# A change to a kernel

A Trainium2 kernel in Tile for eight cores. Each change is traced through the code before it is run; then its result is given, and at the end why.

## The inputs

From the reference program:

~~~python
D_MODEL = 1024
BATCH = 1
SEQ = 1024
DEPTH = 1
CHUNK = 64
N_META = 16
Q_BLOCK = 128
EPS = 1e-6
NEG_INF = -1e30
ROPE_BASE = 10000.0
FOX_HEADS = 8
FOX_HEAD_DIM = D_MODEL // (2 * FOX_HEADS)
FOX_WIDTH = FOX_HEADS * FOX_HEAD_DIM
MLA_HEADS = 8
MLA_NOPE_DIM = 64
MLA_ROPE_DIM = 32
MLA_V_DIM = D_MODEL // (2 * MLA_HEADS)
MLA_Q_RANK = D_MODEL // 4
MLA_KV_RANK = D_MODEL // 8
MLA_QK_DIM = MLA_NOPE_DIM + MLA_ROPE_DIM
MLA_WIDTH = MLA_HEADS * MLA_V_DIM
D_MIX = FOX_WIDTH + MLA_WIDTH
IN_SPLITS = (FOX_WIDTH, FOX_WIDTH, FOX_WIDTH, FOX_HEADS, FOX_WIDTH,
             MLA_Q_RANK, MLA_KV_RANK, MLA_ROPE_DIM, MLA_WIDTH)
D_IN = sum(IN_SPLITS)
kernel_name = "hybrid_fox_mla_parallel_heads"
_drawn_inputs = setup_float32
def setup_float32(seed: int = 0) -> dict:
    key = jax.random.key(0)
    ks = jax.random.split(key, 14)
    n = jax.random.normal
    f32 = jnp.float32
    return {
        "x": n(ks[0], (BATCH, SEQ, D_MODEL), f32),
        "meta": n(ks[1], (N_META, D_MODEL), f32),
        "norm_pre": 1.0 + 0.05 * n(ks[2], (DEPTH, D_MODEL), f32),
        "norm_post": 1.0 + 0.05 * n(ks[3], (DEPTH, D_MODEL), f32),
        "w_in": n(ks[4], (DEPTH, D_MODEL, D_IN), f32) * D_MODEL ** -0.5,
        "b_f": 2.0 + 0.5 * n(ks[5], (DEPTH, FOX_HEADS), f32),
        "q_norm": 1.0 + 0.05 * n(ks[6], (DEPTH, MLA_Q_RANK), f32),
        "w_uq": n(ks[7], (DEPTH, MLA_Q_RANK, MLA_HEADS * MLA_QK_DIM), f32) * MLA_Q_RANK ** -0.5,
        "kv_norm": 1.0 + 0.05 * n(ks[8], (DEPTH, MLA_KV_RANK), f32),
        "w_ukv": n(ks[9], (DEPTH, MLA_KV_RANK, MLA_HEADS * (MLA_NOPE_DIM + MLA_V_DIM)), f32) * MLA_KV_RANK ** -0.5,
        "w_out": n(ks[10], (DEPTH, D_MIX, D_MODEL), f32) * D_MIX ** -0.5,
    }
def setup_float32(seed=0):
    import zlib
    import numpy as np
    out = dict(_drawn_inputs(seed))
    spreads = {}
    factors = {'q_norm': 5.054, 'kv_norm': 3.14}
    for name, (base, spread) in spreads.items():
        noise = np.random.default_rng([zlib.crc32(name.encode()), seed]).standard_normal(out[name].shape)
        drawn = base * np.exp(spread * noise) if base else spread * noise
        out[name] = __import__('jax').numpy.asarray(drawn.astype(out[name].dtype))
    for name, factor in factors.items():
        out[name] = (out[name] * factor).astype(out[name].dtype)
    return out
def setup_inputs():
    return {k: jnp.asarray(v).astype(jnp.bfloat16) for k, v in setup_float32(0).items()}
~~~

## The kernel

This version passes the check below. Lines that stand in the diff are not repeated here, as marked.

~~~python
import numpy as np
import ml_dtypes
from concourse import mybir
import concourse.bass as bass
from concourse.masks import make_identity
BF = mybir.dt.bfloat16
F32 = mybir.dt.float32
A = mybir.AluOpType
AF = mybir.ActivationFunctionType
X = mybir.AxisListType.X
PSUM = bass.MemoryType.PSUM
NEG = -1e30
EPS = 1e-6
def input_shard_spec():
    return {}
def _consts():
    p = np.arange(128)
    bf = ml_dtypes.bfloat16
    triS = np.where(p[None, :] > p[:, None], NEG, 0.0)
    triT = triS.T
    mlaS = np.where((p[None, :] >= 64) & (p[:, None] < 64), NEG, 0.0)
    mlaT = mlaS.T
    upper = (p[:, None] <= p[None, :])
    group = ((p[:, None] % 32) == (p[None, :] % 32))
    metacol = (p < 16)[:, None]
    cb = np.concatenate([triS, triT, mlaS, mlaT, upper, group, metacol], axis=1).astype(bf)
    pos = np.concatenate([np.arange(1024) + 16, np.minimum(p, 15)]).astype(np.float32)
    inv = np.float32(10000.0) ** (-np.arange(0, 32, 2, dtype=np.float32) / np.float32(32))
    ang = pos[:, None] * inv[None, :].astype(np.float32)
    rope = np.concatenate([np.cos(ang), np.sin(ang)], axis=1).astype(np.float32)
    return cb, rope
def kernel(tc, ins, outs):
    nc = tc.nc
    cb_np, rope_np = _consts()
    ALL = [list(range(8))]
    x = ins["x"][0]
    w_in = ins["w_in"][0].rearrange("(k p) c -> p k c", p=128)
# ... lines 38 to 44 stand in the diff
        xTm = pool.tile([128, 8, 128], BF, name="xTm")
        g8 = pool.tile([8, 128], BF, name="g8")
        nc.sync.dma_start(out=g8[:], in_=ins["norm_pre"][0].rearrange("(k p) -> k p", p=128))
# ... lines 48 to 72 stand in the diff
        wlat = pool.tile([128, 8, 416], BF, name="wlat")
        nc.sync.dma_start(out=wlat[:], in_=w_in[:, :, 2056:2472])
        cb_d = nc.inline_tensor(cb_np)
        cb = pool.tile([128, 769], BF, name="cb")
        nc.sync.dma_start(out=cb[:], in_=cb_d[:, :])
        triS, triT, mlaS, mlaT = (cb[:, 128 * n:128 * n + 128] for n in range(4))
        bfb = pool.tile([128, 1], BF, name="bfb")
        nc.sync.dma_start(out=bfb[:], in_=ins["b_f"][0:1, bass.ds(pid, 1)].partition_broadcast(128))
        norms = pool.tile([128, 3], BF, name="norms")
        nc.sync.dma_start(out=norms[:, 0:2], in_=ins["q_norm"][0].rearrange("(k p) -> p k", p=128))
        nc.sync.dma_start(out=norms[:, 2:3], in_=ins["kv_norm"][0].rearrange("(k p) -> p k", p=128))
        rope_d = nc.inline_tensor(rope_np)
        rope_own = pool.tile([128, 32], F32, name="rope_own")
        nc.sync.dma_start(out=rope_own[:], in_=rope_d[bass.ds(pid * 128, 128), :])
        rope_meta = pool.tile([128, 32], F32, name="rope_meta")
        nc.sync.dma_start(out=rope_meta[:], in_=rope_d[1024:1152, :])
        wukv = pool.tile([128, 1024], BF, name="wukv")
        nc.sync.dma_start(out=wukv[:], in_=ins["w_ukv"][0])
        wuq = pool.tile([128, 2, 768], BF, name="wuq")
        nc.sync.dma_start(out=wuq[:], in_=ins["w_uq"][0].rearrange("(k p) c -> p k c", p=128))
        wukv_own = pool.tile([128, 128], BF, name="wukv_own")
        nc.sync.dma_start(out=wukv_own[:], in_=ins["w_ukv"][0][:, bass.ds(pid * 128, 128)])
        wout = pool.tile([128, 8, 1024], BF, name="wout")
        gpost = pool.tile([128, 256], BF, name="gpost")
        xres = pool.tile([128, 4, 256], BF, name="xres")
        def late_loads():
            for n in range(2):
                nc.sync.dma_start(out=wout[64 * n:64 * n + 64, :, :],
                                  in_=ins["w_out"][0][512 * n:512 * n + 512, :].rearrange("(r p) c -> p r c", p=64))
            xv = x.rearrange("(q t) d -> t q d", q=4)
            for g in range(4):
                nc.sync.dma_start(out=gpost[32 * g:32 * g + 32, :],
                                  in_=ins["norm_post"][0, 256 * g:256 * g + 256].partition_broadcast(32))
                nc.sync.dma_start(out=xres[32 * g:32 * g + 32, :, :],
                                  in_=xv[bass.ds(pid * 32, 32), :, 256 * g:256 * g + 256])
        eps = pool.tile([128, 1], F32, name="eps")
        nc.vector.memset(eps[:], EPS)
        onec = pool.tile([128, 1], BF, name="onec")
        nc.vector.memset(onec[:], 1.0)
        one32 = pool.tile([128, 1], F32, name="one32")
# ... lines 113 to 119 stand in the diff
        pay = pool.tile([128, 8, 322], BF, name="pay")
# ... lines 121 to 128 stand in the diff
        ones32 = pool.tile([128, 128], F32, name="ones32")
        nc.gpsimd.memset(ones32[:], 1.0)
        ones32 = ones32[:]
        mcol = {}
        for h in ("fox", "mla"):
            mcol[h] = pool.tile([128, 8, 3], F32, name=f"mcol_{h}")
            nc.gpsimd.memset(mcol[h][:], -3e38)
        kn = pool.tile([128, 8, 97], BF, name="kn")
        nc.gpsimd.memset(kn[:, :, 96:97], 1.0)
        nc.gpsimd.memset(pay[:].bitcast(F32), 0.0)
        nc.gpsimd.memset(pay[:, :, 320:321], 1.0)
        upper_t = pool.tile([128, 257], F32, name="upper_t")
        nc.gpsimd.tensor_copy(upper_t[:], cb[:, 512:769])
        upper, group, mcolmask = upper_t[:, 0:128], upper_t[:, 128:256], upper_t[:, 256:257]
        knm = pool.tile([128, 97], BF, name="knm")
        Vm = pool.tile([128, 65], BF, name="Vm")
        kTm = pool.tile([128, 128], BF, name="kTm")
        for dst in (V[:, 8, 64:65], knm[:, 96:97], Vm[:, 64:65]):
            nc.gpsimd.tensor_copy(dst, mcolmask)
        norm32 = pool.tile([128, 3], F32, name="norm32")
        nc.gpsimd.tensor_copy(norm32[:], norms[:])
        bf32 = pool.tile([128, 1], F32, name="bf32")
        nc.gpsimd.tensor_copy(bf32[:], bfb[:])
        def col(ap, n):
            return ap.rearrange("p (k o) -> p k o", o=1).broadcast_to([128, ap.shape[1], n])
        wn = pool.tile([128, 8, 193], BF, name="wn")
# ... lines 155 to 162 stand in the diff
        z = pool.tile([128, 9], F32, name="z")
        gates = pool.tile([128, 8, 128], F32, name="gates")
# ... lines 165 to 192 stand in the diff
            rstd(rr, ss[:, 0:n], 1024)
# ... lines 194 to 213 stand in the diff
        def silu(t0, n):
            gh = gE[:, t0:t0 + n, :]
            nc.gpsimd.tensor_scalar(gh, gates[:, t0:t0 + n, :], -1.0, 80.0, A.mult, A.min)
            nc.scalar.activation(gh, gh, AF.Exp)
# ... lines 218 to 231 stand in the diff
        nc.vector.scalar_tensor_tensor(nz[:], z[:], -1.0, z[:], A.mult, A.min)
        nc.scalar.activation(nz[:], nz[:], AF.Exp)
        nc.scalar.activation(nz[:], nz[:], AF.Ln, bias=one32[:])
        nc.vector.scalar_tensor_tensor(lf[:], z[:], 0.0, nz[:], A.min, A.subtract)
        nc.vector.tensor_tensor(lf[:, 0:1], lf[:, 0:1], mcolmask, A.mult)
# ... lines 237 to 257 stand in the diff
                nn = 128 * len(tiles)
                if c == 0:
                    nc.scalar.copy(kT[64:67, 512 * c:512 * c + nn], cr[0:3, 0:nn])
                else:
                    nc.vector.tensor_copy(kT[64:67, 512 * c:512 * c + nn], cr[0:3, 0:nn])
        ownG = pool.tile([128, 8, 128], BF, name="ownG")
        nc.vector.tensor_tensor(ownG[:], xT[:, :, bass.ds(dpid * 128, 128)], col(gpre[:], 128), A.mult)
        rown = pool.tile([128, 1], F32, name="rown")
# ... lines 266 to 272 stand in the diff
        def rope(dst, src, tab, nh, scl, eng=None):
            eng = eng or nc.vector
            c = tab[:, 0:16].rearrange("p (o f) -> p o f", o=1).broadcast_to([128, nh, 16])
            s = tab[:, 16:32].rearrange("p (o f) -> p o f", o=1).broadcast_to([128, nh, 16])
            tmp = rot.tile([128, nh, 64], F32, name="rp", tag=f"rp{nh}", bufs=2)
            for o, (xs, t) in enumerate((((0, 16), c), ((16, 32), s), ((0, 16), s), ((16, 32), c))):
                if scl is None:
                    eng.tensor_tensor(tmp[:, :, 16 * o:16 * o + 16], src[:, :, xs[0]:xs[1]], t, A.mult)
                else:
# ... lines 282 to 359 stand in the diff
            if h == "fox":
                return kT[0:rows, 128 * j:128 * j + 128]
            return kTm[0:rows, :] if j == 8 else e[0:rows, j, 128:256]
        def v_of(h, j):
            if h == "fox":
                return V[:, j, :]
            return Vm[:] if j == 8 else e[:, j, 256:321]
        def kspan(h, j0, j1, rows):
            if h == "fox":
# ... lines 369 to 442 stand in the diff
            nc.vector.tensor_copy(mt[:].rearrange("p s f -> p (s f)"), tp2[:, 0:256])
            em = rot.tile([128, 8, 32], BF, name="em", tag="em", bufs=2)
            with tc.collective(replica_groups=ALL, shared_outs=[em[:]], sems=1) as cc:
                (s0,) = cc.sems
                inc = cc.remote_dma_broadcast_einops(em[:], mt[:], remote_sem=s0, rearrange="R P S F -> S P R F")
# ... lines 448 to 454 stand in the diff
                                     start=(rr_ == 0), stop=(rr_ == 7), tile_position=(0, 32 * g))
# ... lines 456 to 462 stand in the diff
            t1 = rot.tile([128, 256], F32, name="t1", tag="t1", bufs=2)
            nc.vector.scalar_tensor_tensor(t1[:], yp[:, 0:256], r1[:, 0:1], gpost[:], A.mult, A.mult)
            yo = rot.tile([128, 256], BF, name="yo", tag="yo", bufs=2)
            nc.vector.tensor_tensor(yo[:], t1[:], xres[:, p, :], A.add)
            yg = rot.tile([128, 8, 256], BF, name="yg", tag="yg", bufs=2)
            with tc.collective(replica_groups=ALL, shared_outs=[yg[:]], sems=1) as cc:
                (s0,) = cc.sems
                inc = cc.remote_dma_broadcast_einops(yg[:], yo[:], remote_sem=s0, repeat="R p f -> S p R f")
                cc.wait_inc(s0, inc, acquire=[yg[:]])
# ... lines 472 to 516 stand in the diff
~~~

## The check

Each version is built for the chip and then run in the instruction-level simulator with its race detector on. The run must end, and the outputs must be finite and agree with the reference within bounds. A version can fail by a data race, a semaphore race, a deadlock, NaN or inf, wrong values, a read of memory that it has not written, or a refusal by the build. The simulator fills memory that was never written with NaN and refuses most reads of bytes that still belong to an earlier tile. Tile gives a tile its slot at its first write; tiles of one tag take their slots in the order in which the code first writes them, while other ready work may be reordered; a deadlock over slots is found when the kernel is built.

## Change 1, to the kernel above

~~~diff
--- before.py
+++ after.py
@@ -38,7 +38,8 @@
     nc.scalar.preload_act_table_set("natural_log_exp_and_others")
     with tc.tile_pool(name="sb", bufs=1) as pool, \
             tc.tile_pool(name="rot", bufs=3) as rot, \
-            tc.tile_pool(name="pp", bufs=1, space=PSUM) as pp:
+            tc.tile_pool(name="pp", bufs=1, space=PSUM) as pp, \
+            tc.manual_schedule():
         def bank(tag, bufs, dt=F32, n=512):
             return pp.tile([128, n], dt, name=tag, tag=tag, bufs=bufs)
         xT = pool.tile([128, 8, 1024], BF, name="xT")
@@ -48,25 +49,27 @@
         def load_x(t0, t1):
             nc.sync.dma_start_transpose(out=xT[:, :, 128 * t0:128 * t1], in_=x[128 * t0:128 * t1, :])
         load_x(0, 1)
-        apid = nc.scalar.partition_id()
-        dpid = nc.vector.partition_id()
-        wqk_raw = pool.tile([128, 8, 128], BF, name="wqk_raw")
-        wn_raw = pool.tile([128, 8, 193], BF, name="wn_raw")
-        def load_w(dst, off, n=64):
-            nc.scalar.dma_start(out=dst, in_=w_in[:, :, bass.ds(apid * n + off, n)])
-        load_w(wqk_raw[:, :, 0:64], 0)
-        load_w(wqk_raw[:, :, 64:128], 512)
-        load_w(wn_raw[:, :, 0:64], 1024)
-        load_w(wn_raw[:, :, 64:128], 1544)
-        load_w(wn_raw[:, :, 128:192], 2472)
-        load_w(wn_raw[:, :, 192:193], 1536, 1)
         ident_t = pool.tile([128, 128], BF, name="ident")
         make_identity(nc, ident_t[:])
         ident = ident_t[:]
-        for t in range(1, 4):
-            load_x(t, t + 1)
+        apid = nc.scalar.partition_id()
+        dpid = nc.vector.partition_id()
+        gpid = nc.gpsimd.partition_id()
+        wqk_raw = pool.tile([128, 8, 128], BF, name="wqk_raw")
+        wn_raw = pool.tile([128, 8, 193], BF, name="wn_raw")
+        def load_w(eng, i, dst, off, n=64):
+            eng.dma_start(out=dst, in_=w_in[:, :, bass.ds(i * n + off, n)])
+        load_w(nc.scalar, apid, wqk_raw[:, :, 0:64], 0)
+        load_w(nc.scalar, apid, wqk_raw[:, :, 64:128], 512)
+        load_w(nc.scalar, apid, wn_raw[:, :, 0:64], 1024)
+        load_x(1, 2)
+        load_x(2, 3)
+        load_w(nc.gpsimd, gpid, wn_raw[:, :, 192:193], 1536, 1)
+        load_w(nc.gpsimd, gpid, wn_raw[:, :, 64:128], 1544)
+        load_w(nc.gpsimd, gpid, wn_raw[:, :, 128:192], 2472)
         nc.vector.memset(xTm[:].bitcast(F32), 0.0)
         nc.sync.dma_start_transpose(out=xTm[:, :, 0:16], in_=ins["meta"][:, :])
+        load_x(3, 4)
         load_x(4, 6)
         load_x(6, 8)
         pid = nc.sync.partition_id()
@@ -113,7 +116,7 @@
         nc.vector.memset(one32[:], 1.0)
         ones9 = pool.tile([128, 9], F32, name="ones9")
         nc.vector.memset(ones9[:], 1.0)
-        gps0 = pp.tile([128, 8], BF, name="gps0", tag="C", bufs=2)
+        gps0 = pp.tile([128, 8], BF, name="gps0", tag="C", bufs=1)
         nc.tensor.transpose(gps0[:], g8[:], ident_t[0:8, 0:8])
         gpre = pool.tile([128, 8], BF, name="gpre")
         nc.vector.tensor_copy(gpre[:], gps0[:])
@@ -121,8 +124,8 @@
         qT = pool.tile([128, 1024], BF, name="qT")
         kT = pool.tile([128, 1152], BF, name="kT")
         nc.gpsimd.memset(qT[64:128, :].bitcast(F32), 0.0)
+        nc.gpsimd.memset(kT[64:128, :].bitcast(F32), 0.0)
         nc.gpsimd.memset(qT[64:67, :], 1.0)
-        nc.gpsimd.memset(kT[64:128, :].bitcast(F32), 0.0)
         nc.gpsimd.memset(kT[96:97, 0:1040], 1.0)
         V = pool.tile([128, 9, 65], BF, name="V")
         nc.gpsimd.memset(V[:, 0:8, 64:65], 1.0)
@@ -155,8 +158,14 @@
         wqk = pool.tile([128, 8, 128], BF, name="wqk")
         nc.vector.scalar_tensor_tensor(wqk[:, :, 0:64], wqk_raw[:, :, 0:64], 0.125, col(gpre[:], 64), A.mult, A.mult)
         nc.vector.tensor_tensor(wqk[:, :, 64:128], wqk_raw[:, :, 64:128], col(gpre[:], 64), A.mult)
-        for c0, c1 in ((0, 64), (64, 128), (128, 193)):
+        def fold_wn(c0, c1):
             nc.vector.tensor_tensor(wn[:, :, c0:c1], wn_raw[:, :, c0:c1], col(gpre[:], c1 - c0), A.mult)
+        junkw = pool.tile([128, 512], BF, name="junkw")
+        nc.vector.memset(junkw[:].bitcast(F32), 0.0)
+        def warm(n, w=512):
+            ps = bank("B", 2)
+            for _ in range(n):
+                nc.tensor.matmul(ps[:, 0:w], lhsT=junkw[:, 0:128], rhs=junkw[:, 0:w], start=True, stop=True)
         r = pool.tile([128, 9], F32, name="r")
         rh = pool.tile([128, 9], BF, name="rh")
         rl = pool.tile([128, 9], BF, name="rl")
@@ -165,28 +174,25 @@
         gE = pool.tile([128, 8, 128], F32, name="gE")
         gs = pool.tile([128, 8, 128], BF, name="gs")
         rbs = pool.tile([128, 1152], F32, name="rbs")
+        Ob = bank("O", 1)
+        Oall = Ob[:, 0:455].rearrange("p (s c) -> p s c", s=7)
+        ssall = Ob[:, 456:465]
         def blk(t):
             return xTm[:] if t == 8 else xT[:, :, 128 * t:128 * t + 128]
         def rstd(dst, src, n):
             nc.scalar.activation(dst, src, AF.Ln, bias=eps[:], scale=1.0 / n)
             nc.scalar.activation(dst, dst, AF.Exp, scale=-0.5)
         def project(t0, n):
-            qk = bank("A", 3)
-            nat = bank("B", 3)
-            ss = bank("C", 2)
+            qk = bank("A", 4)
+            ss = ssall[:, t0:t0 + n]
             for u in range(n):
                 src = blk(t0 + u)
                 sq = rot.tile([128, 8, 128], BF, name="sq", tag="sq", bufs=4)
-                if (t0 + u) % 3 == 2:
-                    nc.vector.tensor_tensor(sq[:], src, src, A.mult)
-                else:
-                    nc.scalar.activation(sq[:], src, AF.Square)
+                nc.scalar.activation(sq[:], src, AF.Square)
                 for k in range(8):
                     nc.tensor.matmul(qk[:, 128 * u:128 * u + 128], lhsT=wqk[:, k, :], rhs=src[:, k, :],
                                      start=(k == 0), stop=(k == 7))
-                for k in range(8):
-                    nc.tensor.matmul(nat[:, 193 * u:193 * u + 193], lhsT=src[:, k, :], rhs=wn[:, k, :],
-                                     start=(k == 0), stop=(k == 7))
+                yield
                 for k in range(8):
                     nc.tensor.matmul(ss[:, u:u + 1], lhsT=sq[:, k, :], rhs=onec[:], start=(k == 0), stop=(k == 7))
             rr = r[:, t0:t0 + n]
@@ -194,20 +200,27 @@
             nc.vector.tensor_copy(rh[:, t0:t0 + n], rr)
             nc.vector.tensor_tensor(rl[:, t0:t0 + n], rr, rh[:, t0:t0 + n], A.subtract)
             yield
-            rb = bank("C", 2)
+            nat = bank("B", 2)
+            for u in range(n):
+                src = blk(t0 + u)
+                for k in range(8):
+                    nc.tensor.matmul(nat[:, 193 * u:193 * u + 193], lhsT=src[:, k, :], rhs=wn[:, k, :],
+                                     start=(k == 0), stop=(k == 7))
+            rb = bank("C", 1)
             for u in range(n):
                 j = t0 + u
                 o = rb[:, 128 * u:128 * u + 128]
                 nc.tensor.matmul(o, lhsT=rh[:, j:j + 1].to_broadcast([128, 128]), rhs=ident, start=True, stop=False)
                 nc.tensor.matmul(o, lhsT=rl[:, j:j + 1].to_broadcast([128, 128]), rhs=ident, start=False, stop=True)
             c0, w = 128 * t0, 128 * n
-            nc.scalar.copy(rbs[:, c0:c0 + w], rb[:, 0:w])
             src = nat[:, 0:193 * n].rearrange("p (b c) -> p b c", b=n)
-            nc.vector.tensor_tensor(V[:, t0:t0 + n, 0:64], src[:, :, 0:64], col(rr, 64), A.mult)
             zz = z[:, 0:1] if t0 == 8 else z[:, 1 + t0:1 + t0 + n]
             nc.vector.tensor_tensor(zz, src[:, :, 192], rr, A.mult)
+            nc.vector.tensor_tensor(V[:, t0:t0 + n, 0:64], src[:, :, 0:64], col(rr, 64), A.mult)
             if t0 < 8:
                 nc.vector.tensor_tensor(gates[:, t0:t0 + n, :], src[:, :, 64:192], col(rr, 128), A.mult)
+            nc.scalar.copy(rbs[:, c0:c0 + w], rb[:, 0:w])
+            if t0 < 8:
                 nc.vector.tensor_tensor(qT[0:64, c0:c0 + w], qk[0:64, 0:w], rbs[0:64, c0:c0 + w], A.mult)
             nc.vector.tensor_tensor(kT[0:64, c0:c0 + w], qk[64:128, 0:w], rbs[64:128, c0:c0 + w], A.mult)
             yield
@@ -218,14 +231,32 @@
             nc.scalar.activation(gh, gh, AF.Ln, bias=one32[:])
             nc.scalar.activation(gh, gh, AF.Exp, scale=-1.0)
             nc.gpsimd.tensor_tensor(gs[:, t0:t0 + n, :], gates[:, t0:t0 + n, :], gh, A.mult)
-        prev = None
-        for t0, n in ((0, 2), (2, 2), (4, 2), (6, 2), (8, 1)):
-            cur = project(t0, n)
-            next(cur)
-            if prev is not None:
-                next(prev)
-            prev = cur
-        next(prev)
+        warm(10)
+        pr = [project(t0, n) for t0, n in ((0, 2), (2, 2), (8, 1), (4, 2), (6, 2))]
+        next(pr[0])
+        warm(3)
+        next(pr[0])
+        next(pr[0])
+        warm(2)
+        next(pr[1])
+        fold_wn(0, 64)
+        fold_wn(64, 193)
+        warm(2)
+        next(pr[0])
+        next(pr[1])
+        next(pr[2])
+        next(pr[1])
+        next(pr[2])
+        next(pr[1])
+        next(pr[3])
+        next(pr[3])
+        next(pr[2])
+        next(pr[3])
+        next(pr[4])
+        next(pr[4])
+        next(pr[3])
+        next(pr[4])
+        next(pr[4])
         nz = pool.tile([128, 9], F32, name="nz")
         lf = pool.tile([128, 9], F32, name="lf")
         nc.vector.tensor_scalar(z[:], z[:], bf32[:, 0:1], None, A.add)
@@ -237,21 +268,22 @@
         pre = pool.tile([128, 9], F32, name="pre")
         nc.vector.memset(pre[:, 0:1], 0.0)
         nc.vector.tensor_tensor_scan(pre[:, 1:9], ones9[:, 0:8], lf[:, 0:8], 0.0, A.mult, A.add)
-        cps = bank("C", 2)
-        nc.tensor.matmul(cps[:, 0:9], lhsT=upper, rhs=lf[:], start=True, stop=False)
-        nc.tensor.matmul(cps[:, 0:9], lhsT=ones32, rhs=pre[:], start=False, stop=True)
         ncum = pool.tile([128, 9], F32, name="ncum")
-        nc.vector.tensor_scalar(ncum[:], cps[:, 0:9], -1.0, None, A.mult)
-        nc.vector.tensor_tensor(ncum[:, 0:1], ncum[:, 0:1], mcolmask, A.mult)
         n3 = pool.tile([128, 9, 3], BF, name="n3")
-        for s in range(3):
-            nc.vector.tensor_copy(n3[:, :, s], ncum[:])
-            if s < 2:
-                nc.vector.tensor_tensor(ncum[:], ncum[:], n3[:, :, s], A.subtract)
+        def cum_mm():
+          cps = bank("C", 1)
+          nc.tensor.matmul(cps[:, 0:9], lhsT=upper, rhs=lf[:], start=True, stop=False)
+          nc.tensor.matmul(cps[:, 0:9], lhsT=ones32, rhs=pre[:], start=False, stop=True)
+          nc.vector.tensor_scalar(ncum[:], cps[:, 0:9], -1.0, None, A.mult)
+          nc.vector.tensor_tensor(ncum[:, 0:1], ncum[:, 0:1], mcolmask, A.mult)
+          for s in range(3):
+              nc.vector.tensor_copy(n3[:, :, s], ncum[:])
+              if s < 2:
+                  nc.vector.tensor_tensor(ncum[:], ncum[:], n3[:, :, s], A.subtract)
         def cum_rows():
             for c in range(3):
                 tiles = range(4 * c, min(9, 4 * c + 4))
-                cr = bank("C", 2)
+                cr = bank("C", 1)
                 for u, j in enumerate(tiles):
                     src = 0 if j == 8 else j + 1
                     nc.tensor.matmul(cr[0:3, 128 * u:128 * u + 128], lhsT=n3[:, src, :], rhs=ident, start=True, stop=True)
@@ -266,7 +298,6 @@
         nc.vector.tensor_copy(rown[:], r[:, bass.ds(dpid, 1)])
         metaG = pool.tile([128, 8, 128], BF, name="metaG")
         nc.gpsimd.tensor_tensor(metaG[:], xTm[:], col(gpre[:], 128), A.mult)
-        cum_rows()
         qn = pool.tile([128, 8, 96], BF, name="qn")
         rp = pool.tile([128, 8, 64], F32, name="rp")
         e = pool.tile([128, 8, 322], BF, name="e")
@@ -282,78 +313,79 @@
                     eng.scalar_tensor_tensor(tmp[:, :, 16 * o:16 * o + 16], src[:, :, xs[0]:xs[1]], scl, t, A.mult, A.mult)
             eng.tensor_tensor(dst[:, :, 0:16], tmp[:, :, 0:16], tmp[:, :, 16:32], A.subtract)
             eng.tensor_tensor(dst[:, :, 16:32], tmp[:, :, 32:48], tmp[:, :, 48:64], A.add)
-        def mla_pre():
-            lat = bank("A", 3)
+        latb = {}
+        ro, rm = rown[:], r[:, 8:9]
+        cl = pool.tile([128, 416], BF, name="cl")
+        clm = pool.tile([128, 160], BF, name="clm")
+        junk = pool.tile([128, 256], F32, name="junk")
+        s2 = pool.tile([128, 3], F32, name="s2")
+        rs2 = pool.tile([128, 3], F32, name="rs2")
+        cT = pool.tile([128, 512], BF, name="cT")
+        kr1 = pool.tile([128, 1, 32], BF, name="kr1")
+        def mla_lat():
+            lat = bank("A", 4)
             for k in range(8):
                 nc.tensor.matmul(lat[:, 0:416], lhsT=ownG[:, k, :], rhs=wlat[:, k, :], start=(k == 0), stop=(k == 7))
-            latm = bank("A", 3)
+            latm = bank("A", 4)
             for k in range(8):
                 nc.tensor.matmul(latm[:, 0:160], lhsT=metaG[:, k, :], rhs=wlat[:, k, 256:416], start=(k == 0), stop=(k == 7))
-            ro, rm = rown[:], r[:, 8:9]
-            cl = pool.tile([128, 416], BF, name="cl")
-            clm = pool.tile([128, 160], BF, name="clm")
             nc.vector.tensor_scalar(cl[:], lat[:, 0:416], ro, None, A.mult)
             nc.vector.tensor_scalar(clm[:], latm[:, 0:160], rm, None, A.mult)
-            junk = pool.tile([128, 256], F32, name="junk")
-            s2 = pool.tile([128, 3], F32, name="s2")
             nc.scalar.activation(junk[:], lat[:, 0:256], AF.Square, scale=ro, accum_out=s2[:, 0:1])
             nc.scalar.activation(junk[:, 0:128], lat[:, 256:384], AF.Square, scale=ro, accum_out=s2[:, 1:2])
             nc.scalar.activation(junk[:, 0:128], latm[:, 0:128], AF.Square, scale=rm, accum_out=s2[:, 2:3])
-            rs2 = pool.tile([128, 3], F32, name="rs2")
             rstd(rs2[:, 0:1], s2[:, 0:1], 256)
             rstd(rs2[:, 1:3], s2[:, 1:3], 128)
-            yield
-            tp = bank("B", 3, BF, 1024)
+        def mla_tp():
+            tp = bank("B", 2, BF, 1024)
             for n in range(3):
                 nc.tensor.transpose(tp[:, 128 * n:128 * n + 128], cl[:, 128 * n:128 * n + 128], ident)
             nc.tensor.transpose(tp[:, 384:512], clm[:, 0:128], ident)
-            cT = pool.tile([128, 512], BF, name="cT")
             nc.vector.tensor_scalar(cT[:, 0:128], tp[:, 0:128], norm32[:, 0:1], None, A.mult)
             nc.vector.tensor_scalar(cT[:, 128:256], tp[:, 128:256], norm32[:, 1:2], None, A.mult)
             nc.vector.tensor_scalar(cT[:, 256:512], tp[:, 256:512], norm32[:, 2:3], None, A.mult)
-            kr1 = pool.tile([128, 1, 32], BF, name="kr1")
             rope(kr1[:], cl[:, 384:416].rearrange("p (o f) -> p o f", o=1), rope_own[:], 1, None, nc.gpsimd)
             nc.gpsimd.tensor_copy(kn[:, :, 64:96], kr1[:].broadcast_to([128, 8, 32]))
             rope(knm[:, 64:96].rearrange("p (o f) -> p o f", o=1), clm[:, 128:160].rearrange("p (o f) -> p o f", o=1),
                  rope_meta[:], 1, None, nc.gpsimd)
-            yield
-            kvm = bank("C", 2)
+        def mla_q(n):
+            qp = bank("A", 4)
+            for k in range(2):
+                nc.tensor.matmul(qp[:, 0:384], lhsT=cT[:, 128 * k:128 * k + 128], rhs=wuq[:, k, 384 * n:384 * n + 384],
+                                 start=(k == 0), stop=(k == 1))
+            v = qp[:, 0:384].rearrange("p (h c) -> p h c", h=4)
+            nc.scalar.activation(qn[:, 4 * n:4 * n + 4, 0:64], v[:, :, 0:64], AF.Copy, scale=rs2[:, 0:1])
+            rope(qn[:, 4 * n:4 * n + 4, 64:96], v[:, :, 64:96], rope_own[:], 4, rs2[:, 0:1])
+        def mla_kv(n):
+            kvp = bank("A", 4)
+            nc.tensor.matmul(kvp[:], lhsT=cT[:, 256:384], rhs=wukv[:, 512 * n:512 * n + 512], start=True, stop=True)
+            v = kvp[:].rearrange("p (h c) -> p h c", h=4)
+            nc.vector.tensor_scalar(kn[:, 4 * n:4 * n + 4, 0:64], v[:, :, 0:64], rs2[:, 1:2], None, A.mult)
+            nc.scalar.activation(pay[:, 4 * n:4 * n + 4, 256:320], v[:, :, 64:128], AF.Copy, scale=rs2[:, 1:2])
+        def mla_kvm():
+            kvm = bank("C", 1)
             nc.tensor.matmul(kvm[:, 0:128], lhsT=cT[:, 384:512], rhs=wukv_own[:], start=True, stop=True)
-            for n in range(2):
-                kvp = bank("A", 3)
-                nc.tensor.matmul(kvp[:], lhsT=cT[:, 256:384], rhs=wukv[:, 512 * n:512 * n + 512], start=True, stop=True)
-                v = kvp[:].rearrange("p (h c) -> p h c", h=4)
-                nc.vector.tensor_scalar(kn[:, 4 * n:4 * n + 4, 0:64], v[:, :, 0:64], rs2[:, 1:2], None, A.mult)
-                nc.scalar.activation(pay[:, 4 * n:4 * n + 4, 256:320], v[:, :, 64:128], AF.Copy, scale=rs2[:, 1:2])
             nc.scalar.activation(knm[:, 0:64], kvm[:, 0:64], AF.Copy, scale=rs2[:, 2:3])
             nc.scalar.activation(Vm[:, 0:64], kvm[:, 64:128], AF.Copy, scale=rs2[:, 2:3])
-            yield
-            for n in range(2):
-                qp = bank("A", 3)
-                for k in range(2):
-                    nc.tensor.matmul(qp[:, 0:384], lhsT=cT[:, 128 * k:128 * k + 128], rhs=wuq[:, k, 384 * n:384 * n + 384],
-                                     start=(k == 0), stop=(k == 1))
-                v = qp[:, 0:384].rearrange("p (h c) -> p h c", h=4)
-                nc.scalar.activation(qn[:, 4 * n:4 * n + 4, 0:64], v[:, :, 0:64], AF.Copy, scale=rs2[:, 0:1])
-                rope(qn[:, 4 * n:4 * n + 4, 64:96], v[:, :, 64:96], rope_own[:], 4, rs2[:, 0:1])
-            yield
-            tk = bank("B", 3, BF, 1024)
+        def mla_tk():
+            tk = bank("B", 2, BF, 1024)
             for hh in range(8):
                 nc.tensor.transpose(tk[0:97, 128 * hh:128 * hh + 128], kn[:, hh, :], ident)
             nc.scalar.copy(pay[0:97, :, 128:256], tk[0:97, :].rearrange("p (h c) -> p h c", h=8))
-            tm = bank("B", 3, BF, 1024)
+        def mla_tm():
+            tm = bank("C", 1, BF, 1024)
             nc.tensor.transpose(tm[0:97, 0:128], knm[:], ident)
-            nc.vector.tensor_copy(kTm[0:97, :], tm[0:97, 0:128])
-            yield
-            tq = bank("B", 3, BF, 1024)
+            nc.scalar.copy(kTm[0:97, :], tm[0:97, 0:128])
+        def mla_tq():
+            tq = bank("B", 2, BF, 1024)
             for hh in range(8):
                 nc.tensor.transpose(tq[0:96, 128 * hh:128 * hh + 128], qn[:, hh, :], ident)
             nc.vector.tensor_copy(pay[0:96, :, 0:128], tq[0:96, :].rearrange("p (h c) -> p h c", h=8))
+        def mla_send():
             with tc.collective(replica_groups=ALL, shared_outs=[e[:]], sems=1) as cc:
                 (s0,) = cc.sems
                 inc = cc.remote_dma_broadcast_einops(e[:], pay[:], remote_sem=s0, rearrange="R P S F -> S P R F")
                 cc.wait_inc(s0, inc, acquire=[e[:]])
-            yield
         def q_of(h, i, rows):
             return qT[0:rows, 128 * i:128 * i + 128] if h == "fox" else e[0:rows, i, 0:128]
         def k_of(h, j, rows):
@@ -369,74 +401,77 @@
                 return kT[0:rows, 128 * j0:128 * j1].rearrange("p (j c) -> p j c", c=128)
             return e[0:rows, j0:j1, 128:256]
         def max_meta(h):
-            rows = 67 if h == "fox" else 96
-            ps = bank("C", 2)
+            ps = bank("B", 2)
             for i in range(8):
-                nc.tensor.matmul(ps[:, 16 * i:16 * i + 16], lhsT=q_of(h, i, rows), rhs=k_of(h, 8, rows)[:, 0:16],
+                nc.tensor.matmul(ps[:, 16 * i:16 * i + 16], lhsT=q_of(h, i, 128), rhs=k_of(h, 8, 128)[:, 0:16],
                                  start=True, stop=True)
             nc.vector.tensor_reduce(mcol[h][:, :, 2], ps[:, 0:128].rearrange("p (i c) -> p i c", i=8), axis=X, op=A.max)
         def max_block(h, i):
-            rows = 67 if h == "fox" else 96
             for c in range(i // 4 + 1):
                 j0, j1 = 4 * c, min(i + 1, 4 * c + 4)
                 n = 128 * (j1 - j0)
-                ps = bank("B", 3)
+                ps = bank("B", 2)
                 last = j1 == i + 1
-                nc.tensor.matmul(ps[:, 0:n], lhsT=q_of(h, i, rows), rhs=kspan(h, j0, j1, rows), start=True, stop=not last)
+                nc.tensor.matmul(ps[:, 0:n], lhsT=q_of(h, i, 128), rhs=kspan(h, j0, j1, 128), start=True, stop=not last)
                 if last:
                     nc.tensor.matmul(ps[:, n - 128:n], lhsT=ident, rhs=triS if h == "fox" else mlaS, start=False, stop=True)
                 nc.vector.tensor_reduce(mcol[h][:, i, c:c + 1], ps[:, 0:n], axis=X, op=A.max)
+            if i % 4 == 3:
+                half = i // 4
+                m1 = rot.tile([128, 4], F32, name="m1", tag="m1")
+                nc.vector.tensor_reduce(m1[:], mcol[h][:, 4 * half:4 * half + 4, :], axis=X, op=A.max)
+                mb = rot.tile([128, 4], BF, name="mb", tag="mb")
+                nc.vector.tensor_scalar(mb[:], m1[:], -1.0, None, A.mult)
+                mbs[h, half] = mb
+        mbs = {}
         def max_rows(h, half):
-            m1 = rot.tile([128, 4], F32, name="m1", tag="m1")
-            nc.vector.tensor_reduce(m1[:], mcol[h][:, 4 * half:4 * half + 4, :], axis=X, op=A.max)
-            mb = rot.tile([128, 4], BF, name="mb", tag="mb")
-            nc.vector.tensor_scalar(mb[:], m1[:], -1.0, None, A.mult)
-            ps = bank("C", 2)
+            mb = mbs[h, half]
+            ps = bank("C", 1)
             for u in range(4):
                 nc.tensor.matmul(ps[:, 128 * u:128 * u + 128], lhsT=mb[:, u:u + 1].to_broadcast([128, 128]), rhs=ident,
                                  start=True, stop=True)
             if h == "fox":
-                nc.vector.tensor_copy(qT[96:97, 512 * half:512 * half + 512], ps[96:97, :])
+                nc.scalar.copy(qT[96:97, 512 * half:512 * half + 512], ps[96:97, :])
             else:
-                nc.vector.tensor_copy(e[96:97, 4 * half:4 * half + 4, 0:128], ps[96:97, :].rearrange("p (j c) -> p j c", c=128))
+                nc.scalar.copy(e[96:97, 4 * half:4 * half + 4, 0:128], ps[96:97, :].rearrange("p (j c) -> p j c", c=128))
         mix = pool.tile([128, 8, 128], BF, name="mix")
-        def soft(h, i):
-            tiles = [8] + list(range(i + 1))
-            groups = [tiles[n:n + 4] for n in range(0, len(tiles), 4)]
-            pend = []
-            O = bank("C", 2)
-            def pv(item):
-                P, grp = item
-                for u, j in enumerate(grp):
-                    nc.tensor.matmul(O[:, 0:65], lhsT=P[:, 128 * u:128 * u + 128], rhs=v_of(h, j),
-                                     start=(j == 8), stop=(j == i))
-            for grp in groups:
-                ps = bank("A", 3)
-                for u, j in enumerate(grp):
-                    o = ps[:, 128 * u:128 * u + 128]
-                    diag = j == i
-                    nc.tensor.matmul(o, lhsT=k_of(h, j, 97), rhs=q_of(h, i, 97), start=True, stop=not diag)
-                    if diag:
-                        nc.tensor.matmul(o, lhsT=ident, rhs=triT if h == "fox" else mlaT, start=False, stop=True)
-                P = rot.tile([128, 512], BF, name="P", tag="P", bufs=4)
-                n = 128 * len(grp)
-                nc.scalar.activation(P[:, 0:n], ps[:, 0:n], AF.Exp, scale=1.0 if h == "fox" else 96.0 ** -0.5)
-                pend.append((P, grp))
-                if len(pend) > 1:
-                    yield
-                    pv(pend.pop(0))
-            yield
-            pv(pend.pop(0))
+        Obank = {}
+        pend = []
+        def finish_block(h, i):
+            O = Obank.pop((h, i))
             rc = rot.tile([128, 1], F32, name="rc", tag="rc")
             nc.vector.reciprocal(rc[:], O[:, 64:65])
             o0 = 0 if h == "fox" else 64
             nc.vector.scalar_tensor_tensor(mix[:, i, o0:o0 + 64], O[:, 0:64], rc[:, 0:1], gs[:, i, o0:o0 + 64], A.mult, A.mult)
-        def run(g):
-            for _ in g:
-                pass
+        def flush():
+            P, grp = pend.pop(0)
+            for u, (h, i, j) in enumerate(grp):
+                if j == 8:
+                    Obank[h, i] = Oall[:, (i + (8 if h == "mla" else 0)) % 7, :]
+                nc.tensor.matmul(Obank[h, i], lhsT=P[:, 128 * u:128 * u + 128], rhs=v_of(h, j),
+                                 start=(j == 8), stop=(j == i))
+                if j == i:
+                    finish_block(h, i)
+        def soft_group(grp):
+            ps = bank("A", 4)
+            for u, (h, i, j) in enumerate(grp):
+                o = ps[:, 128 * u:128 * u + 128]
+                diag = j == i
+                nc.tensor.matmul(o, lhsT=k_of(h, j, 128), rhs=q_of(h, i, 128), start=True, stop=not diag)
+                if diag:
+                    nc.tensor.matmul(o, lhsT=ident, rhs=triT if h == "fox" else mlaT, start=False, stop=True)
+            P = rot.tile([128, 512], BF, name="P", tag="P", bufs=4)
+            n = 128 * len(grp)
+            nc.scalar.activation(P[:, 0:n], ps[:, 0:n], AF.Exp, scale=1.0 if grp[0][0] == "fox" else 96.0 ** -0.5)
+            pend.append((P, grp))
+            if len(pend) > 2:
+                flush()
+        def groups(h, i0, i1):
+            tiles = [(h, i, j) for i in range(i0, i1) for j in [8] + list(range(i + 1))]
+            return [tiles[n:n + 4] for n in range(0, len(tiles), 4)]
         yw = outs[0][0]
         def piece(p):
-            tp2 = bank("B", 3, BF, 1024)
+            tp2 = bank("B", 2, BF, 1024)
             for u in range(2):
                 nc.tensor.transpose(tp2[:, 128 * u:128 * u + 128], mix[:, 2 * p + u, :], ident)
             mt = rot.tile([128, 8, 32], BF, name="mt", tag="mt", bufs=2)
@@ -448,7 +483,7 @@
                 cc.wait_inc(s0, inc, acquire=[em[:]])
             return em
         def outproj(p, em):
-            yp = bank("A", 3)
+            yp = bank("A", 4)
             for rr_ in range(8):
                 for g in range(4):
                     nc.tensor.matmul(yp[32 * g:32 * g + 32, 0:256], lhsT=em[:, rr_, :], rhs=wout[:, rr_, 256 * g:256 * g + 256],
@@ -456,7 +491,7 @@
             js = rot.tile([128, 256], F32, name="js", tag="js", bufs=2)
             s1 = rot.tile([128, 1], F32, name="s1", tag="s1", bufs=2)
             nc.scalar.activation(js[:], yp[:, 0:256], AF.Square, accum_out=s1[:])
-            gps = bank("C", 2)
+            gps = bank("C", 1)
             nc.tensor.matmul(gps[:, 0:1], lhsT=group, rhs=s1[:], start=True, stop=True)
             r1 = rot.tile([128, 1], F32, name="r1", tag="r1", bufs=2)
             rstd(r1[:], gps[:, 0:1], 1024)
@@ -472,45 +507,64 @@
             for g in range(4):
                 dst = yw[256 * p:256 * p + 256, 256 * g:256 * g + 256].rearrange("(r t) f -> t r f", r=8)
                 nc.sync.dma_start(out=dst, in_=yg[32 * g:32 * g + 32, :, :])
-        pre_steps = mla_pre()
+        mla_lat()
+        cum_mm()
+        mla_tp()
+        cum_rows()
+        mla_q(0)
+        mla_q(1)
+        max_meta("fox")
+        max_block("fox", 0)
+        max_block("fox", 1)
+        mla_kvm()
+        mla_kv(0)
+        mla_kv(1)
+        max_block("fox", 2)
+        mla_tq()
+        max_block("fox", 3)
+        mla_tk()
+        mla_tm()
+        max_block("fox", 4)
+        mla_send()
+        late_loads()
+        max_rows("fox", 0)
         silu(0, 4)
-        max_meta("fox")
-        for i in range(4):
+        fg = groups("fox", 0, 4)
+        for n, i in enumerate((5, 6, 7)):
+            soft_group(fg[n])
             max_block("fox", i)
-            if i == 1:
-                next(pre_steps)
-        max_rows("fox", 0)
-        next(pre_steps)
         silu(4, 4)
-        for i in range(4):
-            max_block("fox", 4 + i)
-            run(soft("fox", i))
-            next(pre_steps)
-        late_loads()
+        for g in fg[3:]:
+            soft_group(g)
         max_rows("fox", 1)
-        for i in range(4):
-            run(soft("fox", 4 + i))
-            if i == 3:
+        fg = groups("fox", 4, 8)
+        for n, g in enumerate(fg):
+            soft_group(g)
+            if n == 3:
                 max_meta("mla")
-                max_block("mla", 0)
-                max_block("mla", 1)
-        max_block("mla", 2)
-        max_block("mla", 3)
+            if n > 3 and n - 4 < 4:
+                max_block("mla", n - 4)
         max_rows("mla", 0)
+        mg = groups("mla", 0, 4)
+        for n, g in enumerate(mg):
+            soft_group(g)
+            if n < 4:
+                max_block("mla", 4 + n)
+        max_rows("mla", 1)
         ems = {}
-        for i in range(4):
-            max_block("mla", 4 + i)
-            run(soft("mla", i))
-            if i % 2:
-                ems[i // 2] = piece(i // 2)
-            if i == 3:
+        mg = groups("mla", 4, 8)
+        for n, g in enumerate(mg):
+            soft_group(g)
+            if n == 2:
+                ems[0] = piece(0)
+                ems[1] = piece(1)
+            if n == 4:
                 outproj(0, ems[0])
-        max_rows("mla", 1)
-        for i in range(4, 8):
-            run(soft("mla", i))
-            if i == 5:
-                ems[2] = piece(2)
+            if n == 6:
                 outproj(1, ems[1])
+        while pend:
+            flush()
+        ems[2] = piece(2)
         ems[3] = piece(3)
         outproj(2, ems[2])
         outproj(3, ems[3])
~~~

### Trace

1. Hunks in order.
 - The scope gains `tc.manual_schedule()`. Weight loads move to the scalar and gpsimd queues, and the `load_x` order changes.
 - Tag C goes to one buffer (`gps0`).
 - The `qT`/`kT` memsets swap order.
 - `fold_wn`, `junkw` and `warm` (tag B) are new. `Ob` (tag O) holds `Oall` and `ssall`.
 - `project` gets a yield per `u`, `qk` on A with 4 buffers, and `nat` in the last stage on B with 2. Its driver is unrolled.
 - `cum_mm` becomes a function, and `mla_pre` is split into functions.
 - The max and score matmuls contract over 128 rows instead of 67, 96 or 97.
 - `max_block` produces `mb`. The softmax becomes `soft_group`/`flush`, with O slots in one bank.
 - The final order is rewritten.

2. PSUM space: does it fit? Tags are A 4, B 2, C 1, O 1. Each is a 2 KiB bank, so 8 banks, which is exactly what the Trainium skill gives per partition. The BF tiles of 1024 columns are also 2 KiB. It fits.

3. Does the generator driver reach every stage, in an order that works?
 - For n=2 the stops are: after qk u=0, after qk u=1, after `rl`, after the `kT` write. That is four `next` calls. For n=1 it is three.
 - pr[0] is called 3 times, then once after `fold_wn`: 4. pr[1] has 4 calls, pr[2] has 3, pr[3] has 4, pr[4] has 4. All stages run.
 - The first `nat` matmul reads `wn` in pr[0]'s fourth call. `fold_wn(0, 64)` and `fold_wn(64, 193)` stand before it, so `wn` is complete.

4. Can a slot wait on a later instruction, now that code order is engine order?
 - A: pr[0] to pr[3] take four banks. pr[4]'s qk needs pr[0]'s bank, whose last reader is the `kT` product in the fourth pr[0] call, already written earlier.
 - B: each `warm` tile and each `nat` ends inside its own call.
 - C: `gps0`, `rb`, `cps`, `cr`, `kvm`, `tm`, the `max_rows` tile and the outproj `gps` each end in their own function before the next opens.
 - `sq` has 4 buffers with about two alive. `P` has 4; `if len(pend) > 2: flush()` leaves at most three alive.
 - `mb` has three rot buffers for four tiles. The fourth, for mla half 1, comes after `max_rows("fox", 0)` has used the first.
 - Every wait points backward, so no cycle appears.

5. Do groups sharing bank O clear one another's bits?
 - The `ss` column takes eight consecutive matmuls, with `start` at k=0, and nothing else in bank O falls between them. Columns 456 to 464 lie past 455.
 - In `flush`, block i runs from j=8 to j=i before block i+1 starts, because `groups` lists tiles in that order. A later `start` clears only the bits of finished sums, and data stays, as the PSUM page of the Trainium skill states.
 - `finish_block` reads on VectorE while TensorE goes on to another slot of the same bank. Both lie in the one tile `Ob`, whose accesses by different engines Tile orders by bank. Slot (i + 8) % 7 repeats only after its reader.
 - No collision or lost sum follows.

6. Are `mix` and the row-96 values ready when used?
 - mla blocks 0 to 3 make 14 tiles, so 4 groups with two pending at the end. The next loop flushes those at n=0 and n=1, and `piece(0)` and `piece(1)` run at n=2.
 - `piece(2)` and `piece(3)` follow `while pend: flush()`.
 - fox 4 to 7 make 30 tiles, so 8 groups. `max_meta("mla")` runs at n=3, and `max_block("mla", 0..3)` at n=4 to 7. `max_rows("mla", 0)` follows, then mla scores.
 - The order is sound.

7. New rows for fox: who writes rows 67 to 127 of `qT` and `kT`?
 - `nc.gpsimd.memset(qT[64:128, :].bitcast(F32), 0.0)` and the same for `kT` cover them all. Rows 64:67 of `qT` become 1 after its zeroing, and rows 64:67 of `kT` come from `cum_rows`.
 - Row 96 of `kT` is 1, and row 96 of `qT` is 0 until `max_rows`. `max_block("fox", 5..7)` read columns from 640 on, while `max_rows("fox", 0)` has written only 0:512, so row 96 adds 0 to the maxima.
 - Closed for fox.

8. New rows for mla in `e`: the source `pay` is zeroed in full by `nc.gpsimd.memset(pay[:].bitcast(F32), 0.0)`. `tq` fills rows 0:96 and `tk` fills rows 0:97, and the broadcast carries all 128 partitions. Rows 97 to 127 of `e` are zero and row 96 of its q part is zero before `max_rows`. Closed for `e`.

9. The meta key for mla is not in `e`: `return kTm[0:rows, :] if j == 8 else e[0:rows, j, 128:256]`.
 - With 128 rows this reads `kTm[0:128, :]`. Who writes rows 97 to 127?
 - The tile is made by `kTm = pool.tile([128, 128], BF, name="kTm")`. The loop after it writes only `V`, `knm` and `Vm` columns.
 - The only write to it is `nc.scalar.copy(kTm[0:97, :], tm[0:97, 0:128])`. The memsets name `kT`, not `kTm`. The omitted line ranges all stand in the diff, and none of them writes rows 97 to 127 of `kTm`.
 - So partitions 97 to 127, 31 rows, are never written. The `before` side asked for 96 rows in `max_meta` and 97 in the scores, so it never touched them.

10. First use: `max_meta("mla")` at n=3 of the fox 4 to 7 loop, `lhsT=q_of(h, i, 128), rhs=k_of(h, 8, 128)[:, 0:16]`. The contraction covers rows 97 to 127. The q side is zero there, but zero times a NaN fill is NaN, so zero rows do not mask the read. If the run went past it, NaN would enter `mcol["mla"][:, :, 2]`, and every mla score with j=8 would read the same rows.

11. Remaining places, briefly.
 - `junkw` is cleared before `warm`.
 - `gpid` serves plain same-dtype copies, legal from gpsimd. The transposing loads stay on sync alone.
 - `kTm` is copied by ScalarE from PSUM into SBUF, which is legal.
 - `mla_kvm` and `mla_kv` precede `tm` and `tk`, and `mla_send` follows `tq` and `tk`.

12. Weighing: the one fault found is certain on every schedule, since no instruction writes `kTm[97:128, :]` and a matmul reads it. Its first symptom is the read of never-written SBUF; NaN in the mla maxima is the consequence, and the nearest other label. The forecast is a failure at that read.

Verdict before the run: it reads memory that it has not written, or goes out of bounds (chance of passing: 4 in 100).

### Result

The version read memory that it had not written, or went out of bounds.

~~~text
concourse.bass_interp.WorkerFailure: Worker process crashed during simulation: 1 (exit code 1), 5 (exit code 1), 7 (exit code 1), 8 (exit code 1)
Worker 1 raised RuntimeError: Attempt to read data for sbuf tensor kTm_198 (id: 40) accessed memory that's partially uninitialized
(The other workers' errors are in this exception's `raised`, and on stderr.)
~~~

## Trying a fix

Steps 9 and 10 found it: `kTm_198` in the message is the tile `kTm`, and "partially uninitialized" fits its unwritten partitions 97 to 127. A repair can supply finite rows there; zeroing at allocation keeps the 128-row contraction. No other printed operand of it lacks rows.

~~~diff
--- before.py
+++ after.py
@@ -147,4 +147,5 @@
         Vm = pool.tile([128, 65], BF, name="Vm")
         kTm = pool.tile([128, 128], BF, name="kTm")
+        nc.gpsimd.memset(kTm[:].bitcast(F32), 0.0)
         for dst in (V[:, 8, 64:65], knm[:, 96:97], Vm[:, 64:65]):
             nc.gpsimd.tensor_copy(dst, mcolmask)
~~~

The memset fills all 128 partitions before `nc.scalar.copy(kTm[0:97, :], tm[0:97, 0:128])` overwrites 97 of them; Tile orders the overlapping writes. Rows 97 to 127 then contribute zero times zero. The view holds 64 whole fp32 words per partition, and no tile or PSUM bank is added. The remaining risk is a fault after `max_meta("mla")`, in the softmax pipeline or output collectives, which the first run never reached. The recounted buffers and groups make that unlikely. Chance of passing: 91 in 100.

The patched version passed the check.

The run confirms that zeroing `kTm` removes the refused read and that the check finds no second fault behind it; it does not show what a chip gives, as the patched version was not run on one. The patch cures the fault: the widened matmuls now read written rows, and no order is added beyond the copy following the memset. It gives up no part of the change, at the cost of one more Pool instruction.

## Why change 1 failed

The deciding rule is that a version can fail by a read of memory that it has not written; it comes from the check's own description. For mla, the kernel before the change asked for 96 rows in `max_meta` and 97 in the scores, which kept both inside the rows that the copy fills.

On a chip (not run) the leftover bytes would meet zero rows of `e`: finite leftovers add 0, but a NaN or infinite bit pattern would spoil the scores, so harm depends on what the SBUF held.

The trace in hindsight. The forecast was right, by the true cause. Step 9 decided it, by asking who writes the added rows of the meta key.

Step 3 holds when recounted: for n=2 the third call ends at the yield after `rl`, and the fourth runs `nat`, after both `fold_wn` calls.

Step 1 is loose where it says that the weight loads move to the scalar and gpsimd queues: all six were on the scalar queue before, three stay there, and three move to gpsimd.

Step 7 is too wide where it says "Row 96 of `kT` is 1": `nc.gpsimd.memset(kT[96:97, 0:1040], 1.0)` sets columns 0 to 1039, and columns 1040 to 1151 keep the 0 of the earlier memset. They are written all the same, so its conclusion stands.

Step 8 is too wide where it says "Rows 97 to 127 of `e` are zero": that is true of the q and k columns, 0 to 255, which are all that the widened matmuls read, while columns 256 to 320 hold values and ones. Its conclusion stands.

Step 9's words on the omitted ranges are borne out by the diff, which prints all of them. Step 4's reading that no slot cycle appears is borne out by the patched version, which passes with the same order.

To carry over. When a change widens the partition range that a matmul contracts over, check every tile that its operand helper can return, for each branch, and find the instruction that writes the added rows; zeros in the other operand do not excuse unwritten ones.
